# A change to a kernel

A Trainium2 kernel in raw Bass. Each change is traced through the code before it is run; then its result is given, and at the end why.

## The inputs

From the reference program:

~~~python
D_MODEL = 2048
BATCH = 1
SEQ = 256
DEPTH = 2
HEAD_DIM = 128
D_MIX = D_MODEL
A_VDIM = 2 * HEAD_DIM
A_HEADS = (D_MIX // 2) // A_VDIM
B_HEADS = (D_MIX // 4) // HEAD_DIM
C_HEADS = (D_MIX // 4) // HEAD_DIM
IDX_HEADS = 16
IDX_DIM = 128
D_FF = 4 * D_MODEL
N_BUCKETS = 32
MAX_DISTANCE = 128
N_BIAS_HEADS = A_HEADS + C_HEADS
TOPK_CAP = 256
Q_BLOCK = 128
ALPHA = (2 * DEPTH) ** 0.25
INIT_BETA = (8 * DEPTH) ** -0.25
LN_EPS = 1e-5
RMS_EPS = 1e-5
NEG_INF = -1e30
SPLIT_SIZES = [
    A_HEADS * 2 * HEAD_DIM,
    A_HEADS * 2 * HEAD_DIM,
    A_HEADS * A_VDIM,
    B_HEADS * HEAD_DIM,
    B_HEADS * HEAD_DIM,
    B_HEADS * HEAD_DIM,
    C_HEADS * HEAD_DIM,
    C_HEADS * HEAD_DIM,
    C_HEADS * HEAD_DIM,
    IDX_HEADS * IDX_DIM,
    IDX_DIM,
    IDX_HEADS,
]
N_IN = sum(SPLIT_SIZES)
SPLIT_POINTS = [int(v) for v in np.cumsum(SPLIT_SIZES)[:-1]]
kernel_name = 'hybrid_diff_stickbreak_dsa_deepnorm'
_drawn_inputs = setup_inputs
def setup_inputs(seed: int = 0) -> dict:
    key = jax.random.key(seed)
    ks = jax.random.split(key, 16)
    f32 = jnp.float32
    x = jax.random.normal(ks[0], (BATCH, SEQ, D_MODEL), f32)
    w_in = jax.random.normal(ks[1], (DEPTH, D_MODEL, N_IN), f32) * D_MODEL ** -0.5
    w_out = jax.random.normal(ks[2], (DEPTH, D_MIX, D_MODEL), f32) * (D_MIX ** -0.5 * INIT_BETA)
    lam_vecs = jax.random.normal(ks[3], (DEPTH, 4, HEAD_DIM), f32) * 0.1
    a_norm_g = 1.0 + 0.02 * jax.random.normal(ks[4], (DEPTH, A_VDIM), f32)
    b_norm_g = 1.0 + 0.02 * jax.random.normal(ks[5], (DEPTH, B_HEADS * HEAD_DIM), f32)
    c_norm_g = 1.0 + 0.02 * jax.random.normal(ks[6], (DEPTH, C_HEADS * HEAD_DIM), f32)
    idx_k_norm_g = 1.0 + 0.02 * jax.random.normal(ks[7], (DEPTH, IDX_DIM), f32)
    idx_k_norm_b = 0.02 * jax.random.normal(ks[8], (DEPTH, IDX_DIM), f32)
    ln1_g = 1.0 + 0.02 * jax.random.normal(ks[9], (DEPTH, D_MODEL), f32)
    ln1_b = 0.02 * jax.random.normal(ks[10], (DEPTH, D_MODEL), f32)
    w_up = jax.random.normal(ks[11], (DEPTH, D_MODEL, D_FF), f32) * D_MODEL ** -0.5
    w_down = jax.random.normal(ks[12], (DEPTH, D_FF, D_MODEL), f32) * (D_FF ** -0.5 * INIT_BETA)
    ln2_g = 1.0 + 0.02 * jax.random.normal(ks[13], (DEPTH, D_MODEL), f32)
    ln2_b = 0.02 * jax.random.normal(ks[14], (DEPTH, D_MODEL), f32)
    rel_bias = 0.2 * jax.random.normal(ks[15], (N_BUCKETS, N_BIAS_HEADS), f32)
    return {'x': x, 'w_in': w_in, 'w_out': w_out, 'lam_vecs': lam_vecs,
            'a_norm_g': a_norm_g, 'b_norm_g': b_norm_g, 'c_norm_g': c_norm_g,
            'idx_k_norm_g': idx_k_norm_g, 'idx_k_norm_b': idx_k_norm_b,
            'ln1_g': ln1_g, 'ln1_b': ln1_b, 'w_up': w_up, 'w_down': w_down,
            'ln2_g': ln2_g, 'ln2_b': ln2_b, 'rel_bias': rel_bias}
def setup_inputs(seed=0):
    import zlib
    import numpy as np
    out = dict(_drawn_inputs(seed))
    spreads = {}
    factors = {'a_norm_g': 7.092, 'b_norm_g': 7.67, 'c_norm_g': 6.163, 'idx_k_norm_b': 2.836}
    for name, (base, spread) in spreads.items():
        noise = np.random.default_rng([zlib.crc32(name.encode()), seed]).standard_normal(out[name].shape)
        drawn = base * np.exp(spread * noise) if base else spread * noise
        out[name] = __import__('jax').numpy.asarray(drawn.astype(out[name].dtype))
    for name, factor in factors.items():
        out[name] = (out[name] * factor).astype(out[name].dtype)
    return out
~~~

## The kernel

This version passes the check below. Parts that the changes do not touch are left out, as marked.

~~~python
import math
from contextlib import ExitStack
import concourse.bass as bass
import numpy as np
from concourse import mybir
F32 = mybir.dt.float32
F32R = mybir.dt.float32r
ALU = mybir.AluOpType
ACT = mybir.ActivationFunctionType
AX_X = mybir.AxisListType.X
P = 128
LN_EPS = 1e-5
RMS_EPS = 1e-5
NEG_INF = -1e30
TAKEN = -3e38
N_BUCKETS = 32
MAX_DISTANCE = 128
IDX_HEADS = 16
TOPK_CAP = 256
COLS = 512
# ... lines 21 to 27 stand in the diff
    if dist < half:
        return max(dist, 0)
    f = np.float32
    large = half + int(f(np.log(f(dist) / f(half))) / f(math.log(MAX_DISTANCE / half)) * f(N_BUCKETS - half))
    return min(large, N_BUCKETS - 1)
def build(nc, x, w_in, w_out, lam_vecs, a_norm_g, b_norm_g, c_norm_g, idx_k_norm_g, idx_k_norm_b,
          ln1_g, ln1_b, w_up, w_down, ln2_g, ln2_b, rel_bias, out):
    _, SEQ, D = x.shape
    DEPTH, _, N_IN = w_in.shape
    D_FF = w_up.shape[2]
    HD = lam_vecs.shape[2]
    N_BIAS = rel_bias.shape[1]
    A_HEADS = D // 2 // (2 * HD)
    TOP_K = min(TOPK_CAP, SEQ // 4)
    SCALE = HD ** -0.5
    IDX_SCALE = IDX_HEADS ** -0.5 * HD ** -0.5
    ALPHA = (2 * DEPTH) ** 0.25
    LAM_INIT = [0.8 - 0.6 * math.exp(-0.3 * layer) for layer in range(DEPTH)]
    KT = D // P
    UNITS = KT // PAIR
    TT = SEQ // P
    HC = COLS // P
    LOAD = 4
    LOADS = KT // LOAD
    assert (D, SEQ, TT, HD, A_HEADS, KT, UNITS) == (2048, 256, 2, P, 4, 16, 8) and TOP_K % 8 == 0
    at_ = np.cumsum([0, 2 * A_HEADS * HD, 2 * A_HEADS * HD, 2 * A_HEADS * HD] + [D // 4] * 6
                    + [IDX_HEADS * HD, HD, IDX_HEADS]).tolist()
    A_Q, A_K, A_V, B_Q, B_K, B_V, C_Q, C_K, C_V, I_Q, I_K, I_W, END = at_
    assert END == N_IN
    KW = END - I_K
    IDX_CHUNKS = IDX_HEADS // HC
    KINDS = ["C", "A", "A", "B"]
    G = len(KINDS)
    MIX_ROWS = [3 * D // 4 // P, 0, D // 4 // P, D // 2 // P]
    PROJ = [("token", C_V, COLS), ("token", I_K, KW)] + [("feature", I_Q + i * COLS, COLS) for i in range(IDX_CHUNKS)]
    IKW, IDX0 = 1, 2
    QCH, KCH, VCH = [], [], []
    for g, (q0, k0, v0) in enumerate([(C_Q, C_K, C_V), (A_Q, A_K, A_V), (A_Q + COLS, A_K + COLS, A_V + COLS), (B_Q, B_K, B_V)]):
        QCH.append(len(PROJ))
        KCH.append(len(PROJ) + 1)
        PROJ += [("feature", q0, COLS), ("feature", k0, COLS)]
        VCH.append(0 if g == 0 else len(PROJ))
        if g > 0:
            PROJ.append(("token", v0, COLS))
    SOFT = [KCH[g] + 1 for g in range(G)]
    N_PROJ = len(PROJ)
    N_OUT = D // COLS
    OUT0 = N_PROJ
    MLP0 = OUT0 + N_OUT
    QUARTERS = D_FF // D
    UPS = D // COLS
    Q_CHUNKS = UPS + N_OUT
    NC = MLP0 + QUARTERS * Q_CHUNKS
    LAST_OUT, LAST_DOWN = MLP0 - 1, NC - 1
    DOWN_LAST0 = NC - N_OUT
    ALL = DEPTH * NC
    KIND, WIDTH = [], []
    for layer in range(DEPTH):
        KIND += [k for k, _, _ in PROJ] + ["token"] * N_OUT
        WIDTH += [w for _, _, w in PROJ] + [COLS] * (NC - N_PROJ)
        for quarter in range(QUARTERS):
            KIND += ["token" if quarter == 0 and j == 0 else "feature" for j in range(UPS)] + ["token"] * N_OUT
    CLOSING = [c % NC in (LAST_OUT, LAST_DOWN) for c in range(ALL)]
    OPENING = [c > 0 and c % NC in (0, MLP0) for c in range(ALL)]
    BANKS, USES, used = [], [], [0] * HC
    order = list(range(HC))
    for kind in KIND:
        BANKS.append(list(order) if kind == "feature" else order[:TT])
        USES.append(list(used))
        for b in BANKS[-1]:
            used[b] += 1
        if kind == "token":
            order = order[TT:] + order[:TT]
    FEATS = [sum(k == "feature" for k in KIND[:c]) for c in range(ALL)]
    UPS_BEFORE = [sum(KIND[d] == "feature" and d % NC >= MLP0 for d in range(c)) for c in range(ALL)]
# ... lines 103 to 109 stand in the diff
        return TT * p + t + 1
    def norm_count(n, t, j):
        return 2 * LOADS * n + LOADS * t + j + 1
    def hidden_count(layer, quarter, k):
        n = k + 1 if quarter > 0 else TT if k < HC else TT + k - HC + 1
        return layer * HID_L + (quarter * KT - (HC - TT) if quarter > 0 else 0) + n
    with ExitStack() as ctx:
        def sb(name, shape, dt=F32):
            return ctx.enter_context(nc.sbuf_tensor(name, shape, dt))
        def sem(name):
            return ctx.enter_context(nc.semaphore(name))
        raw = sb("raw", [P, KT, COLS])
        w_hi = sb("w_hi", [P, RING * PAIR, COLS], F32R)
        w_lo = sb("w_lo", [P, RING * PAIR, COLS], F32R)
        act_a = sb("act_a", [P, KT, 2, SEQ], F32R)
        act_b = sb("act_b", [P, KT, 2, SEQ], F32R)
        y = sb("y", [P, TT, D])
        q_t = sb("q_t", [P, HC, SEQ])
        k_t = sb("k_t", [P, HC, SEQ])
        v_r = sb("v_r", [P, TT, COLS])
        half = sb("half", [P, HC, SEQ])
        bias = sb("bias", [P, N_BIAS, SEQ])
        gains = sb("gains", [P, 2 * HD + 2 * (D // 4) + 2 * HD])
        work = sb("work", [P, 9 * COLS])
        ikw = sb("ikw", [P, TT, KW])
        k_idx_t = sb("k_idx_t", [P, SEQ])
        score = sb("score", [P, 3 * P])
        best = sb("best", [P, TT, 8])
        causal = sb("causal", [P, SEQ])
        ident = sb("ident", [P, P])
        later = sb("later", [P, P])
        below = sb("below", [P, P])
        ones = sb("ones", [P, P])
        eps = sb("eps", [P, 1])
        lam = sb("lam", [P, 2])
        neg_lam = sb("neg_lam", [P, 1])
        neg_init = sb("neg_init", [P, DEPTH])
        one_less = sb("one_less", [P, DEPTH])
        stats = sb("stats", [P, TT, LOADS, 6])
        mv = sb("mv", [P, TT, 2])
        seed = sb("seed", [P, 4])
        seed_ln = sb("seed_ln", [P, 4])
        var = sb("var", [P, 4])
        step = sb("step", [P, 4])
        rstd = sb("rstd", [P, 4])
        nmr = sb("nmr", [P, TT])
        sumsq = sb("sumsq", [P, 4])
        neg_max = sb("neg_max", [P, TT, HC])
        denom = sb("denom", [P, TT, HC])
        r_den = sb("r_den", [P, TT, HC])
        pw = ctx.enter_context(nc.psum_tensor("pw", [P, HC, COLS], F32))
        pa = ctx.enter_context(nc.psum_tensor("pa", [P, HC, COLS], F32))
        skew = nc.dram_tensor("skew", [P * N_BIAS, 3 * P], F32, kind="Internal").ap()
        g_a, g_b, g_c = gains[:, 0:2 * HD], gains[:, 256:768], gains[:, 768:1280]
        g_ik, b_ik = gains[:, 1280:1408], gains[:, 1408:1536]
        s_all = work[:, 0:1536]
# ... lines 166 to 194 left out
        xt_ps = sem("xt_ps")
        a_hi = sem("a_hi")
# ... lines 197 to 237 left out
        ones_set = sem("ones_set")
# ... lines 239 to 245 left out
        lam_exp = sem("lam_exp")
        dve_step = sem("dve_step")
        act_step = sem("act_step")
        stored = sem("stored")
        N_CONSTS = 4
        class Steps:
            def __init__(self, eng, semaphore):
                self.eng, self.sem, self.n = eng, semaphore, 0
            def did(self, ins):
                ins.then_inc(self.sem, 1)
                self.n += 1
            def wait(self):
                self.eng.wait_ge(self.sem, self.n)
        def unit_hi(c, u):
            if CLOSING[c] and u < RING:
                return act_a[:, LOAD * u:LOAD * u + PAIR].rearrange("p k a t -> p k (a t)")
            if OPENING[c] and u >= RING:
                return act_b[:, LOAD * (u - RING):LOAD * (u - RING) + PAIR].rearrange("p k a t -> p k (a t)")
            return w_hi[:, u % RING * PAIR:(u % RING + 1) * PAIR, 0:WIDTH[c]]
        def unit_lo(c, u):
            if CLOSING[c] and u < RING:
                return act_a[:, LOAD * u + PAIR:LOAD * (u + 1)].rearrange("p k a t -> p k (a t)")
            if OPENING[c] and u >= RING:
                return act_b[:, LOAD * (u - RING) + PAIR:LOAD * (u - RING + 1)].rearrange("p k a t -> p k (a t)")
            return w_lo[:, u % RING * PAIR:(u % RING + 1) * PAIR, 0:WIDTH[c]]
        def before_unit(c, u):
            if CLOSING[c]:
                if u < RING:
                    return (c - N_OUT if c % NC == LAST_OUT else c - N_OUT, UNITS - 1)
                return c - 1, u
            if OPENING[c] and u >= RING:
                return c - 1, UNITS - 1
            if u >= RING:
                return c, u - RING
            return c - 1, u if c > 0 and OPENING[c - 1] else u + RING
        x_v = x.rearrange("o (t p) n -> p (o t) n", p=P)
        block = ctx.enter_context(nc.Block())
        @block.sync
        def _(sp):
            in_v = w_in.rearrange("l (k p) n -> l p k n", p=P)
            out_v = w_out.rearrange("l (k p) n -> l p k n", p=P)
            up_v = w_up.rearrange("l (k p) (q n) -> l q p k n", p=P, q=QUARTERS)
            down_v = w_down.rearrange("l (q k p) n -> l q p k n", p=P, q=QUARTERS)
            def load(c, s, src):
                if c > 0:
                    sp.wait_ge(lo_ready, (c - 1) * UNITS + LOAD // PAIR * (s + 1))
                nc.sync.dma_start(raw[:, LOAD * s:LOAD * (s + 1), 0:WIDTH[c]], src).then_inc(landed[s], 16)
            def load_gains(layer):
                if layer > 0:
                    sp.wait_ge(rows_ready, TT * G * layer)
                for dst, src in ((g_a, a_norm_g), (g_b, b_norm_g), (g_c, c_norm_g), (g_ik, idx_k_norm_g), (b_ik, idx_k_norm_b)):
                    nc.sync.dma_start(dst, src[layer:layer + 1, :].broadcast_to([P, src.shape[1]])).then_inc(gains_landed, 16)
                nc.sync.dma_start(lam_in, lam_vecs.rearrange("l m d -> l (m d)")[layer:layer + 1, :].broadcast_to([P, 4 * HD])) \
                    .then_inc(lam_landed, 16)
            _, col0, width0 = PROJ[0]
            def load_x(p):
                cols = slice(PIECES[p][0] * P, PIECES[p][1] * P)
# ... lines 303 to 310 stand in the diff
                if u in (1, 3, 5):
                    load_x(2 + u // 2)
            for layer in range(DEPTH):
                for c, (_, col, width) in enumerate(PROJ):
                    for s in range(LOADS):
                        if layer == 0 and c == 0:
                            continue
                        load(layer * NC + c, s, in_v[layer, :, LOAD * s:LOAD * (s + 1), col:col + width])
                    if layer == 0 and c == IDX0:
                        load_gains(0)
                for n in range(N_OUT):
                    for s in range(LOADS):
                        k = MIX_ROWS[s]
                        load(layer * NC + OUT0 + n, s, out_v[layer, :, k:k + LOAD, n * COLS:(n + 1) * COLS])
                for quarter in range(QUARTERS):
                    for j in range(Q_CHUNKS):
                        w, n = (up_v, j) if j < UPS else (down_v, j - UPS)
                        for s in range(LOADS):
                            load(layer * NC + MLP0 + quarter * Q_CHUNKS + j, s,
                                 w[layer, quarter, :, LOAD * s:LOAD * (s + 1), n * COLS:(n + 1) * COLS])
                    if quarter == 0 and layer + 1 < DEPTH:
                        load_gains(layer + 1)
            out_x = out.rearrange("o (t p) n -> p (o t) n", p=P)
            for t in range(TT):
                for j in range(LOADS):
                    cols = slice(j * COLS, (j + 1) * COLS)
                    sp.wait_ge(out_ready[t][j], 1)
                    nc.sync.dma_start(out_x[:, t, cols], y[:, t, cols]).then_inc(stored, 16)
            sp.wait_ge(stored, 16 * LOADS * TT)
        @block.gpsimd
        def _(pool):
            n_step = 0
            def mask(dst, cols, compare, base, mult, step_, fill, init):
                nonlocal n_step
                nc.gpsimd.memset(dst, init).then_inc(pool_step, 1)
                n_step += 1
                pool.wait_ge(pool_step, n_step)
                return nc.gpsimd.affine_select(out=dst, in_=dst, compare_op=compare, fill=fill, base=base,
                                               pattern=[[step_, cols]], channel_multiplier=mult)
            mask(ident[:], P, ALU.is_equal, 0, 1, -1, 0.0, 1.0).then_inc(consts, 1)
            mask(later[:], P, ALU.is_gt, 0, 1, -1, 0.0, 1.0).then_inc(consts, 1)
            mask(below[:], P, ALU.is_gt, 0, -1, 1, 0.0, 1.0).then_inc(consts, 1)
            mask(causal[:], SEQ, ALU.is_ge, P, 1, -1, NEG_INF, 0.0).then_inc(consts, 1)
            table = score[:, 0:N_BUCKETS * N_BIAS]
            nc.gpsimd.dma_start(table, rel_bias.rearrange("(o b) h -> o (b h)", o=1).broadcast_to([P, N_BUCKETS * N_BIAS])) \
                .then_inc(setup_dma, 16)
            pool.wait_ge(setup_dma, 16)
            table_v = table.rearrange("p (b h) -> p h b", h=N_BIAS)
            by_j = [bucket_of(SEQ - 1 - j) for j in range(3 * P)]
            j0 = 0
            for j in range(1, 3 * P + 1):
                if j == 3 * P or by_j[j] != by_j[j0]:
                    b = by_j[j0]
                    last = nc.gpsimd.tensor_copy(vec[:, :, j0:j], table_v[:, :, b:b + 1].broadcast_to([P, N_BIAS, j - j0]))
                    j0 = j
            last.then_inc(pool_step, 1)
            n_step += 1
# ... lines 368 to 399 left out
        def _(pe):
# ... lines 401 to 403 left out
            def feature_unit(c, u):
                hi, lo = unit_hi(c, u), unit_lo(c, u)
                pe.wait_ge(lo_ready, c * UNITS + u + 1)
                for n, b in enumerate(BANKS[c]):
# ... lines 408 to 410 left out
                    for i in range(PAIR):
                        k = PAIR * u + i
                        nc.tensor.matmul(pw[:, b, :], hi[:, i, cols], act_a[:, k].rearrange("p a t -> p (a t)"),
                                         start=(k == 0), stop=False)
                    for i in range(PAIR):
                        k = PAIR * u + i
                        last = nc.tensor.matmul(pw[:, b, SEQ:2 * SEQ], lo[:, i, cols], act_a[:, k, 0, :],
# ... lines 418 to 422 left out
            def token_k(c, u, t, src, i):
# ... lines 424 to 426 left out
                nc.tensor.matmul(pw[:, b, 0:width], x_hi, hi[:, i, :], start=(k == 0), stop=False)
                nc.tensor.matmul(pw[:, b, 0:width], x_hi, lo[:, i, :], start=False, stop=False)
                return nc.tensor.matmul(pw[:, b, 0:width], x_lo, hi[:, i, :], start=False, stop=(k == KT - 1))
# ... lines 430 to 443 left out
            def turn_first(p, t):
                pe.wait_ge(x_landed[p], 16)
                n = TT * p + t
                if n >= HC:
                    pe.wait_ge(a_ready, n - HC + 1)
                k0, k1 = PIECES[p]
                for k in range(k0, k1):
                    last = nc.tensor.transpose(pa[:, n % HC, (k - k0) * P:(k - k0 + 1) * P], y[:, t, k * P:(k + 1) * P], ident[:])
                last.then_inc(xt_ps, 1)
            def turn_x(e, t, j):
# ... lines 454 to 456 left out
                for i in range(HC):
                    last = nc.tensor.transpose(pa[:, j, i * P:(i + 1) * P],
                                               y[:, t, (HC * j + i) * P:(HC * j + i + 1) * P], ident[:])
                last.then_inc(xt_ps, 1)
            def turn_hidden(layer, t):
                pe.wait_ge(rows_relu, TT * layer + t + 1)
                for i in range(HC):
                    last = nc.tensor.transpose(pa[:, t, i * P:(i + 1) * P], hidden_rows[:, t, i * P:(i + 1) * P], ident[:])
# ... lines 465 to 468 left out
            def turn_k_idx(layer):
                pe.wait_ge(kidx_ready, layer + 1)
                for t in range(TT):
                    last = nc.tensor.transpose(pa[:, 3, t * P:(t + 1) * P], ikw[:, t, 0:HD], ident[:])
                last.then_inc(kidx_ps, 1)
            def row_products(keys, done):
                for h in range(HC):
                    last = nc.tensor.matmul(pa[:, 0, h * P:(h + 1) * P], q_t[:, h, 0:P], keys(h)[:, 0:P], start=True, stop=True)
                last.then_inc(done, 1)
                for h in range(HC):
                    last = nc.tensor.matmul(pa[:, 1 + h // 2, h % 2 * SEQ:(h % 2 + 1) * SEQ], q_t[:, h, P:SEQ], keys(h),
# ... lines 480 to 488 left out
            def scores(layer, g):
# ... lines 490 to 497 left out
                for h in range(HC):
                    nc.tensor.matmul(pa[:, h // 2, h % 2 * SEQ:(h % 2 + 1) * SEQ], k_t[:, h, 0:P], q_t[:, h, :],
                                     start=True, stop=True)
                for h in range(HC):
                    last = nc.tensor.matmul(pa[:, 2, h * P:(h + 1) * P], k_t[:, h, P:SEQ], q_t[:, h, P:SEQ],
                                            start=True, stop=True)
                last.then_inc(z_ps, 1)
            def log_after(layer):
                pe.wait_ge(keep_ready, layer + 1)
                keep1 = top[:, 1024:1536].rearrange("p (h t) -> p h t", h=HC)
                for b in range(2):
                    nc.tensor.matmul(pa[:, b, :], later[:], top[:, b * COLS:(b + 1) * COLS], start=True, stop=False)
                    nc.tensor.matmul(pa[:, b, :].rearrange("p (h t) -> p h t", h=2)[:, :, P:SEQ], ones[:],
                                     keep1[:, 2 * b:2 * b + 2, :], start=False, stop=True)
                nc.tensor.matmul(pa[:, 2, :], later[:], top[:, 1024:1536], start=True, stop=True).then_inc(after_ps, 1)
            def turn_probs(layer, g):
                heads = HC if KINDS[g] == "C" else 2
                for t in range(TT):
# ... lines 516 to 521 left out
                    for i in range(heads * (t + 1)):
                        h, kt = divmod(i, t + 1)
                        last = nc.tensor.transpose(pa[:, t + i // HC, i % HC * P:(i % HC + 1) * P],
                                                   src[:, h, kt * P:(kt + 1) * P], ident[:])
                    last.then_inc(pt_ps, 1)
            def attend(layer, g):
# ... lines 528 to 534 left out
                for t in range(TT):
                    if kind != "B":
                        pe.wait_ge(pt_sb, N_SOFT * layer + TT * g + t + 1)
                    for h in range(heads):
                        for kt in range(t + 1):
# ... lines 540 to 544 left out
                            last = nc.tensor.matmul(pa[:, t, h * width:(h + 1) * width], p_t,
                                                    v_r[:, kt, h * width:(h + 1) * width], start=(kt == 0), stop=(kt == t))
                    last.then_inc(o_ps, 1)
            def turn_rows(layer, g):
                for t in range(TT):
                    pe.wait_ge(rows_ready, TT * (G * layer + g) + t + 1)
                    for i in range(HC):
                        last = nc.tensor.transpose(pa[:, 2 + t, i * P:(i + 1) * P], rows[:, t, i * P:(i + 1) * P], ident[:])
# ... lines 553 to 578 left out
            def mixer(layer):
                for lc in range(MLP0):
# ... lines 581 to 586 left out
                        continue
                    for u in range(UNITS):
                        if c == 0:
                            p = [k0 <= PAIR * u < k1 for k0, k1 in PIECES].index(True)
                            pe.wait_ge(a_ready, first_count(p, TT - 1))
                        if lc == OUT0 and u % 2 == 0:
                            pe.wait_ge(mix_ready, TT * G * layer + u + 2)
                        if KIND[c] == "feature":
                            feature_unit(c, u)
                        elif c == 0 and u == 0:
                            pe.wait_ge(first_k_lo, 1)
                            for t in range(TT):
                                token_k(c, u, t, act_a, 0)
                            pe.wait_ge(lo_ready, 1)
                            for t in range(TT):
                                last = token_k(c, u, t, act_a, 1)
                            last.then_inc(unit_free, 1)
                        else:
                            token_unit(c, u, act_a if lc < OUT0 else act_b)
                        for p, at in enumerate(TURN_AT):
                            if c == 0 and u == at:
                                for t in range(TT):
                                    turn_first(p, t)
                        if (lc, u) == (IKW + 1, 4):
                            turn_k_idx(layer)
                        if IDX0 < lc <= IDX0 + IDX_CHUNKS and u == 1:
                            index_logits(layer, lc - 1 - IDX0)
                        for g in range(G):
                            v = SOFT[g]
                            if (lc, u) == (v + 1, 0) and KINDS[g] != "B":
                                turn_probs(layer, g)
                            if (lc, u) == (v + 1, 2):
                                attend(layer, g)
                            if (lc, u) == (v + 1, 4):
                                turn_rows(layer, g)
                            if (lc, u) == (v, 1):
                                scores(layer, g)
                            if KINDS[g] == "B" and (lc, u) == (v, 6):
                                log_after(layer)
            def mlp(layer):
                for quarter in range(QUARTERS):
                    for j in range(Q_CHUNKS):
                        c = layer * NC + MLP0 + quarter * Q_CHUNKS + j
                        if OPENING[c]:
                            open_block(c, 2 * layer + 1)
                            continue
                        if CLOSING[c]:
                            close_block(c, 2 * layer + 2)
                            continue
                        for u in range(UNITS):
                            if j < UPS:
                                feature_unit(c, u)
                                if (quarter, j, u) == (0, 1, 1):
                                    turn_hidden(layer, 1)
                                continue
                            if j == UPS:
                                pe.wait_ge(b_ready, hidden_count(layer, quarter, PAIR * u + 1))
# ... lines 644 to 656 stand in the diff
        @block.scalar
        def _(act):
            steps = Steps(act, act_step)
            nc.scalar.preload_act_table_set("natural_log_exp_and_others")
            def split_hi(c, u):
                if c == 0:
                    if u > 0:
                        act.wait_ge(first_landed[u], 16)
                elif u % (LOAD // PAIR) == 0:
                    act.wait_ge(landed[u * PAIR // LOAD], 16 * c)
                before, v = before_unit(c, u)
                if before >= 0 and v < UNITS - 1:
                    act.wait_ge(unit_free, before * (UNITS - 1) + v + 1)
                elif before >= 0:
                    b = BANKS[before][-1]
                    act.wait_ge(bank_full[b], USES[before][b] + 1)
                i = 0
                if c == 0 and u == 0:
                    act.wait_ge(first_k_landed, 16)
                    i = 1
                    nc.scalar.activation(unit_hi(c, u)[:, 0:1, :], raw[:, 0:1, 0:WIDTH[c]], ACT.Copy).then_inc(first_k_hi, 1)
                    act.wait_ge(first_landed[0], 16)
                nc.scalar.activation(unit_hi(c, u)[:, i:PAIR, :], raw[:, PAIR * u + i:PAIR * (u + 1), 0:WIDTH[c]], ACT.Copy) \
                    .then_inc(hi_ready, 1)
            def copy_halves(c):
                for n, b in enumerate(BANKS[c]):
                    act.wait_ge(bank_full[b], USES[c][b] + 1)
                    nc.scalar.activation(half[:, n, :], pw[:, b, SEQ:2 * SEQ], ACT.Copy).then_inc(half_copied, 1)
            def hidden_hi(c):
                k0 = HC * ((c % NC - MLP0) % Q_CHUNKS)
                for n in range(HC):
                    act.wait_ge(hid_ready, HC * UPS_BEFORE[c] + n + 1)
                    nc.scalar.activation(act_b[:, k0 + n, 0, :], hidden[:, n, :], ACT.Copy).then_inc(b_hi, 1)
            def turned_hidden_hi(layer, t):
                act.wait_ge(ht_ps, TT * layer + t + 1)
                nc.scalar.activation(act_b[:, 0:HC, 0, t * P:(t + 1) * P], pa[:, t, :].rearrange("p (i t) -> p i t", i=HC),
                                     ACT.Copy).then_inc(b_hi, 1)
            def take_first(p, t):
                act.wait_ge(xt_ps, first_count(p, t))
                k0, k1 = PIECES[p]
                nc.scalar.activation(act_a[:, k0:k1, 0, t * P:(t + 1) * P],
# ... lines 698 to 704 stand in the diff
                        split_hi(0, u)
            def take_x(e, t, j):
                act.wait_ge(xt_ps, x_count(e, t, j))
                nc.scalar.activation(act_a[:, HC * j:HC * (j + 1), 0, t * P:(t + 1) * P],
                                     pa[:, j, :].rearrange("p (i t) -> p i t", i=HC), ACT.Copy).then_inc(a_hi, 1)
            def power(dst, ln, src, scale):
                steps.did(nc.scalar.activation(ln, src, ACT.Ln, bias=eps[:], scale=scale))
                steps.wait()
                return nc.scalar.activation(dst, ln, ACT.Exp, scale=-0.5)
            def index_relu(layer, i):
                for t in range(TT):
                    n = TT * (IDX_CHUNKS * layer + i) + t + 1
                    act.wait_ge(idx_ps, n)
                    if i > 0:
                        act.wait_ge(idx_added, n - TT)
                    lo, hi = (0, 1) if t == 0 else (1, 3)
                    nc.scalar.activation(s_all[:, lo * COLS:hi * COLS], pa[:, lo:hi, :].rearrange("p b n -> p (b n)"), ACT.Relu) \
                        .then_inc(idx_relu, 1)
            def exps(layer, g, t):
                act.wait_ge(logits_ready, N_SOFT * layer + TT * g + t + 1)
                s = (S0, S1)[t]
                for h in range(HC):
                    last = nc.scalar.activation(s[:, h, :], s[:, h, :], ACT.Exp, bias=neg_max[:, t, h:h + 1],
                                                accum_out=denom[:, t, h:h + 1])
                last.then_inc(exp_done, 1)
            def copy_probs(layer, g):
                heads = HC if KINDS[g] == "C" else 2
                for t in range(TT):
                    act.wait_ge(pt_ps, N_SOFT * layer + TT * g + t + 1)
                    n = heads * P * (t + 1)
                    o = heads * P * t
                    nc.scalar.activation(mid[:, o:o + n], pa[:, t:HC, :].rearrange("p b n -> p (b n)")[:, 0:n], ACT.Copy) \
                        .then_inc(pt_sb, 1)
            def stick_abs(layer):
                act.wait_ge(z_ps, layer + 1)
                nc.scalar.activation(mid, pa[:, 0:3, :].rearrange("p b n -> p (b n)"), ACT.Abs, scale=SCALE).then_inc(z_abs, 1)
            def stick_log1p(layer):
                act.wait_ge(z_abs, layer + 1)
                steps.did(nc.scalar.activation(mid, mid, ACT.Exp, scale=-1.0))
                steps.wait()
                nc.scalar.activation(mid, mid, ACT.Ln, bias=1.0).then_inc(log1p_done, 1)
            def stick_exp(layer):
                act.wait_ge(log_a, layer + 1)
                nc.scalar.activation(mid, mid, ACT.Exp).then_inc(a_exp, 1)
            def square_sums(layer, g):
                kind = KINDS[g]
                for t in range(TT):
                    act.wait_ge(o_ps, TT * (G * layer + g) + t + 1)
                    if kind == "C":
                        act.wait_ge(rows_scaled, TT * layer + t + 1)
                    for h in range(2 if kind == "A" else 1):
                        w = COLS // 2 if kind == "A" else COLS
                        src = (rows if kind == "C" else pa)[:, t, h * w:(h + 1) * w]
                        steps.did(nc.scalar.activation(junk[:, t * COLS + h * w:t * COLS + (h + 1) * w], src, ACT.Square,
                                                       accum_out=sumsq[:, 2 * t + h:2 * t + h + 1]))
                steps.wait()
                if kind == "A":
# ... lines 762 to 764 left out
            def take_rows(layer, g):
                for t in range(TT):
                    act.wait_ge(ot_ps, TT * (G * layer + g) + t + 1)
                    nc.scalar.activation(act_b[:, HC * g:HC * (g + 1), 0, t * P:(t + 1) * P],
                                         pa[:, 2 + t, :].rearrange("p (i t) -> p i t", i=HC), ACT.Copy).then_inc(mix_hi, 1)
# ... lines 770 to 803 left out
            def mixer(layer):
                for lc in range(MLP0):
# ... lines 806 to 815 left out
                    for u in range(UNITS):
# ... lines 817 to 824 left out
                        if (lc, u) == (IDX0 + 1, 0):
                            act.wait_ge(kidx_ps, layer + 1)
                            nc.scalar.activation(k_idx_t[:], pa[:, 3, 0:SEQ], ACT.Copy).then_inc(kidx_sb, 1)
# ... lines 828 to 880 left out
        def _(dve):
# ... lines 882 to 891 left out
                                    unit_hi(c, u)[:, 0:1, :].bitcast(F32), ALU.subtract).then_inc(first_k_lo, 1)
                dve.wait_ge(hi_ready, c * UNITS + u + 1)
                V.tensor_tensor(unit_lo(c, u)[:, i:PAIR, :], raw[:, PAIR * u + i:PAIR * (u + 1), 0:WIDTH[c]],
                                unit_hi(c, u)[:, i:PAIR, :].bitcast(F32), ALU.subtract).then_inc(lo_ready, 1)
            def full(c, b):
                dve.wait_ge(bank_full[b], USES[c][b] + 1)
            def add_halves(c, dst):
                for n, b in enumerate(BANKS[c]):
                    dve.wait_ge(half_copied, HC * FEATS[c] + n + 1)
                    V.tensor_tensor(dst[:, n, :], pw[:, b, 0:SEQ], half[:, n, :], ALU.add).then_inc(bank_free[b], 1)
            def take_values(c, t):
                b = BANKS[c][t]
                full(c, b)
                V.tensor_copy(v_r[:, t, :], pw[:, b, :]).then_inc(bank_free[b], 1)
            def take_hidden(c):
                k0 = HC * ((c % NC - MLP0) % Q_CHUNKS)
                layer, quarter = c // NC, (c % NC - MLP0) // Q_CHUNKS
                for n, b in enumerate(BANKS[c]):
                    dve.wait_ge(half_copied, HC * FEATS[c] + n + 1)
                    V.tensor_tensor(hidden[:, n, :], pw[:, b, 0:SEQ], half[:, n, :], ALU.add).then_inc(bank_free[b], 1)
                    dve.wait_ge(bank_free[b], USES[c][b] + 1)
                    V.scalar_tensor_tensor(out=hidden[:, n, :], in0=hidden[:, n, :], scalar=0.0, in1=hidden[:, n, :],
                                           op0=ALU.max, op1=ALU.mult).then_inc(hid_ready, 1)
                for n in range(HC):
                    k = k0 + n
                    dve.wait_ge(b_hi, hidden_count(layer, quarter, k))
                    V.tensor_tensor(act_b[:, k, 1, :], hidden[:, n, :], act_b[:, k, 0, :].bitcast(F32), ALU.subtract) \
                        .then_inc(b_ready, 1)
            def take_hidden_rows(c, t):
                b = BANKS[c][t]
                full(c, b)
                did(V.tensor_scalar(hidden_rows[:, t, :], pw[:, b, :], 0.0, None, ALU.max))
                steps.wait()
                V.tensor_tensor(hidden_rows[:, t, :], hidden_rows[:, t, :], pw[:, b, :], ALU.mult).then_inc(bank_free[b], 1)
                dve.wait_ge(bank_free[b], USES[c][b] + 1)
                dve.sem_inc(rows_relu, 1)
            def turned_hidden_lo(layer, t):
                dve.wait_ge(b_hi, HID_L * layer + t + 1)
                V.tensor_tensor(act_b[:, 0:HC, 1, t * P:(t + 1) * P], pa[:, t, :].rearrange("p (i t) -> p i t", i=HC),
                                act_b[:, 0:HC, 0, t * P:(t + 1) * P].bitcast(F32), ALU.subtract).then_inc(b_ready, 1)
            def add_to_y(c, n, t, with_stats):
                first = c % NC < MLP0 + Q_CHUNKS
                b = BANKS[c][t]
                full(c, b)
                piece = y[:, t, n * COLS:(n + 1) * COLS]
                if first:
                    V.scalar_tensor_tensor(out=piece, in0=piece, scalar=ALPHA, in1=pw[:, b, :], op0=ALU.mult, op1=ALU.add) \
                        .then_inc(bank_free[b], 1)
                else:
                    V.tensor_tensor(piece, piece, pw[:, b, :], ALU.add).then_inc(bank_free[b], 1)
                if with_stats:
                    dve.wait_ge(bank_free[b], USES[c][b] + 1)
                    did(V.bn_stats(stats[:, t, n, :], piece))
            def take_first_lo(p, t):
                dve.wait_ge(a_hi, first_count(p, t))
                k0, k1 = PIECES[p]
                V.tensor_tensor(act_a[:, k0:k1, 1, t * P:(t + 1) * P],
# ... lines 949 to 955 stand in the diff
                        split_lo(0, u)
            def take_x_lo(e, t, j):
                dve.wait_ge(a_hi, x_count(e, t, j))
                V.tensor_tensor(act_a[:, HC * j:HC * (j + 1), 1, t * P:(t + 1) * P],
                                pa[:, j, :].rearrange("p (i t) -> p i t", i=HC),
                                act_a[:, HC * j:HC * (j + 1), 0, t * P:(t + 1) * P].bitcast(F32), ALU.subtract) \
                    .then_inc(a_ready, 1)
            def refine(lo, hi, src, scale, eps_value):
                did(V.tensor_scalar(var[:, lo:hi], src, scale, eps_value, ALU.mult, ALU.add))
                did(V.tensor_tensor(step[:, lo:hi], seed[:, lo:hi], seed[:, lo:hi], ALU.mult))
                steps.wait()
                did(V.tensor_tensor(step[:, lo:hi], step[:, lo:hi], var[:, lo:hi], ALU.mult))
                steps.wait()
                did(V.tensor_scalar(step[:, lo:hi], step[:, lo:hi], -0.5, 1.5, ALU.mult, ALU.add))
                steps.wait()
                did(V.tensor_tensor(rstd[:, lo:hi], step[:, lo:hi], seed[:, lo:hi], ALU.mult))
                steps.wait()
            def aggregate(t):
                steps.wait()
                V.bn_aggr(mv[:, t, :], stats[:, t, :, :].rearrange("p a b -> p (a b)")).then_inc(var_ready, 1)
            def scales(n, t):
                dve.wait_ge(ln_seed, TT * n + t + 1)
                refine(t, t + 1, mv[:, t, 1:2], 1.0, LN_EPS)
                V.scalar_tensor_tensor(out=nmr[:, t:t + 1], in0=mv[:, t, 0:1], scalar=-1.0, in1=rstd[:, t:t + 1],
                                       op0=ALU.mult, op1=ALU.mult).then_inc(rstd_ready, 1)
            def gain(n, t, j):
                cols = slice(j * COLS, (j + 1) * COLS)
                dve.wait_ge(ln_landed, 32 * (n + 1))
                dve.wait_ge(centred, norm_count(n, t, j))
                V.tensor_tensor(y[:, t, cols], y[:, t, cols], ln_g[:, cols], ALU.mult).then_inc(gained, 1)
            def last_gain(n, t, j):
                cols = slice(j * COLS, (j + 1) * COLS)
                dve.wait_ge(var_ready, TT * n + t + 1)
                V.scalar_tensor_tensor(out=y[:, t, cols], in0=y[:, t, cols], scalar=mv[:, t, 0:1], in1=ln_g[:, cols],
                                       op0=ALU.subtract, op1=ALU.mult).then_inc(gained, 1)
            def last_offset(n, t, j):
                cols = slice(j * COLS, (j + 1) * COLS)
                dve.wait_ge(gained, norm_count(n, t, j))
                V.scalar_tensor_tensor(out=y[:, t, cols], in0=y[:, t, cols], scalar=rstd[:, t:t + 1], in1=ln_b[:, cols],
                                       op0=ALU.mult, op1=ALU.add).then_inc(out_ready[t][j], 1)
            def lambda_sums(layer):
                dve.wait_ge(lam_landed, 16 * (layer + 1))
                did(V.tensor_tensor(lam_products, lam_pairs[:, :, 0, :], lam_pairs[:, :, 1, :], ALU.mult))
                steps.wait()
                V.tensor_reduce(lam[:], lam_products, AX_X, ALU.add).then_inc(lam_sum, 1)
            def lambda_value(layer):
                dve.wait_ge(lam_exp, layer + 1)
                did(V.tensor_scalar(neg_lam[:], lam[:, 1:2], lam[:, 0:1], neg_init[:, layer:layer + 1],
                                    ALU.subtract, ALU.add))
            def take_ikw(c):
                for t in range(TT):
                    b = BANKS[c][t]
                    full(c, b)
                    V.tensor_copy(ikw[:, t, :], pw[:, b, 0:KW]).then_inc(bank_free[b], 1)
                    dve.wait_ge(bank_free[b], USES[c][b] + 1)
                    did(V.bn_stats(stats[:, t, 0, :], ikw[:, t, 0:HD]))
                steps.wait()
# ... lines 1013 to 1059 left out
            def logits(layer, g, t):
# ... lines 1061 to 1064 left out
                ps = pa[:, 0, :] if t == 0 else pa[:, 1:3, :].rearrange("p b n -> p (b n)")
# ... lines 1066 to 1093 left out
            def scale_rows(layer, g):
                did(V.reciprocal(r_den[:].rearrange("p t h -> p (t h)"), denom[:].rearrange("p t h -> p (t h)")))
                steps.wait()
                for t in range(TT):
                    dve.wait_ge(o_ps, TT * (G * layer + g) + t + 1)
                    V.tensor_tensor(rows[:, t, :].rearrange("p (h d) -> p h d", h=HC),
                                    pa[:, t, :].rearrange("p (h d) -> p h d", h=HC),
                                    r_den[:, t, :].unsqueeze(2).broadcast_to([P, HC, HD]), ALU.mult).then_inc(rows_scaled, 1)
            def finish_rows(layer, g):
# ... lines 1103 to 1110 left out
                for t in range(TT):
                    parts = 2 if kind == "A" else 1
                    w = COLS // parts
                    for h in range(parts):
                        src = (rows if kind == "C" else pa)[:, t, h * w:(h + 1) * w]
# ... lines 1116 to 1120 left out
            def take_rows_lo(layer, g):
                for t in range(TT):
                    dve.wait_ge(mix_hi, TT * (G * layer + g) + t + 1)
                    V.tensor_tensor(act_b[:, HC * g:HC * (g + 1), 1, t * P:(t + 1) * P],
                                    pa[:, 2 + t, :].rearrange("p (i t) -> p i t", i=HC),
# ... lines 1126 to 1128 left out
            def stick_scale(layer):
                dve.wait_ge(z_abs, layer + 1)
                did(V.tensor_scalar(s_all, pa[:, 0:3, :].rearrange("p b n -> p (b n)"), SCALE, None, ALU.mult))
# ... lines 1132 to 1144 left out
            def stick_log_a(layer):
                dve.wait_ge(after_ps, layer + 1)
                V.tensor_tensor(mid, mid, pa[:, 0:3, :].rearrange("p b n -> p (b n)"), ALU.subtract).then_inc(log_a, 1)
# ... lines 1148 to 1278 left out
            V.memset(ones[:], 1.0).then_inc(ones_set, 1)
# ... lines 1280 to 1316 left out
~~~

## The check

Each version is built for the chip and then run in the instruction-level simulator with its race detector on. The run must end, and the outputs must be finite and agree with the reference within bounds. A version can fail by a data race, a semaphore race, a deadlock, NaN or inf, wrong values, a read of memory that it has not written, or a refusal by the build. The simulator fills memory that was never written with NaN and refuses most reads of bytes that still belong to an earlier tile.

## Change 1, to the kernel above

~~~diff
--- before.py
+++ after.py
@@ -21,7 +21,7 @@
 PAIR = 2
 RING = 4
 WARM = 9
-WARM_FIRST = 6
+WARM_FIRST = 4
 AHEAD = 2
 def bucket_of(dist):
     half = N_BUCKETS // 2
@@ -103,7 +103,8 @@
     HID_L = QUARTERS * KT - (HC - TT)
     N_SOFT = (G - 1) * TT
     PIECES = [(0, PAIR)] + [(PAIR, HC)] + [(HC * j, HC * (j + 1)) for j in range(1, LOADS)]
-    TURN_AT = [None, 0, 0, 2, 4]
+    TURN_AT = [None, None, 0, 2, 4]
+    FIRST_SPLITS = [(0,), (1, 2), (3, 4), (5, 6), (7,)]
     def x_count(e, t, j):
         return TT * len(PIECES) + 2 * LOADS * (e - 1) + LOADS * t + j + 1
     def first_count(p, t):
@@ -303,8 +304,8 @@
                 nc.sync.dma_start(y[:, :, cols], x_v[:, :, cols]).then_inc(x_landed[p], 16)
             load_x(0)
             nc.sync.dma_start(raw[:, 0:1, :], in_v[0, :, 0:1, col0:col0 + width0]).then_inc(first_k_landed, 16)
+            load_x(1)
             nc.sync.dma_start(raw[:, 1:PAIR, :], in_v[0, :, 1:PAIR, col0:col0 + width0]).then_inc(first_landed[0], 16)
-            load_x(1)
             for u in range(1, UNITS):
                 ks = slice(PAIR * u, PAIR * (u + 1))
                 nc.sync.dma_start(raw[:, ks, :], in_v[0, :, ks, col0:col0 + width0]).then_inc(first_landed[u], 16)
@@ -644,13 +645,14 @@
                             token_unit(c, u, act_b)
             def warm(n):
                 for _ in range(n):
-                    nc.tensor.matmul(pa[:, HC - 1, 0:P], ones[:], ones[:], start=True, stop=True)
+                    nc.tensor.matmul(pw[:, HC - 1, 0:P], ones[:], ones[:], start=True, stop=True)
             pe.wait_ge(ones_set, 1)
             warm(WARM)
             pe.wait_ge(consts, 1)
-            for t in range(TT):
-                turn_first(0, t)
-            warm(WARM_FIRST)
+            for p in range(2):
+                for t in range(TT):
+                    turn_first(p, t)
+                warm(WARM_FIRST)
             for layer in range(DEPTH):
                 mixer(layer)
                 mlp(layer)
@@ -698,7 +700,7 @@
                                      pa[:, (TT * p + t) % HC, 0:(k1 - k0) * P].rearrange("p (i t) -> p i t", i=k1 - k0),
                                      ACT.Copy).then_inc(a_hi, 1)
             def first_chunk():
-                for p, units in enumerate([(0,), (1,), (2, 3, 4), (5, 6), (7,)]):
+                for p, units in enumerate(FIRST_SPLITS):
                     for t in range(TT):
                         take_first(p, t)
                     for u in units:
@@ -949,7 +951,7 @@
                                 pa[:, (TT * p + t) % HC, 0:(k1 - k0) * P].rearrange("p (i t) -> p i t", i=k1 - k0),
                                 act_a[:, k0:k1, 0, t * P:(t + 1) * P].bitcast(F32), ALU.subtract).then_inc(a_ready, 1)
             def first_chunk():
-                for p, units in enumerate([(0,), (1,), (2, 3, 4), (5, 6), (7,)]):
+                for p, units in enumerate(FIRST_SPLITS):
                     for t in range(TT):
                         take_first_lo(p, t)
                     for u in units:
~~~

### Trace

1. Hunks in order.
 - `WARM_FIRST` goes from 6 to 4: the count of dummy matmuls per `warm(WARM_FIRST)` call.
 - `TURN_AT` becomes `[None, None, 0, 2, 4]`: piece 1 is no longer transposed inside the unit loop. `FIRST_SPLITS = [(0,), (1, 2), (3, 4), (5, 6), (7,)]` is new.
 - The sync queue: `load_x(1)` moves ahead of the `raw[:, 1:PAIR, :]` load. Buffers `y` and `raw`; semaphores `x_landed[1]`, `first_landed[0]`.
 - `warm` writes `pw[:, HC - 1, 0:P]` (pw bank 3) in place of pa bank 3. The prologue runs pieces 0 and 1 through `turn_first`, each followed by `warm(4)`. Banks pa 0 to 3, pw 3; semaphore `xt_ps`.
 - ACT and DVE `first_chunk` loops take `FIRST_SPLITS`; unit 2 moves from piece 2's group to piece 1's. Touches `w_hi`, `w_lo`, `hi_ready`, `lo_ready`.

2. `WARM_FIRST` and the matmul operands. `nc.tensor.matmul(pw[:, HC - 1, 0:P], ones[:], ones[:], start=True, stop=True)` writes 128 fp32 columns, 512 bytes of a 2 KiB bank. The operand `ones` is written by `V.memset(ones[:], 1.0).then_inc(ones_set, 1)`, and `pe.wait_ge(ones_set, 1)` stands before the first `warm`. The output lies in PSUM, which is TensorE's only target. Legal. No semaphore is incremented by warm, so a changed count disturbs no wait.

3. Can a leftover in pw bank 3 spoil a sum? Order begins as [0, 1, 2, 3]. Chunk 0 is `("token", C_V, COLS)`, so BANKS[0] = [0, 1], and the order becomes [2, 3, 0, 1]. Chunk 1 is `("token", I_K, KW)`, BANKS[1] = [2, 3], with KW = 128 + 16 = 144. Bank 3 is therefore first taken by chunk 1, t = 1. `start=(k == 0)` stands on its first matmul over columns 0:144. The Trainium skill's PSUM page says that a first matmul clears the has_written bits of the whole bank over the quadrants written and then overwrites its outputs. Columns 0:128, holding the warm value 128.0, are overwritten, and 128:144 as well. The later `start=False` matmuls add to that. The sum is clean.

4. Can another engine meet the warm writes in pw bank 3? All warm calls precede `mixer(0)` in the PE stream. Readers of pw go through `full(c, b)` or `act.wait_ge(bank_full[b], ...)`, with USES + 1 of the chunk, or on DVE through `half_copied`, which ACT increments after that wait. The first reader of bank 3 is chunk 1's `take_ikw`, which waits for bank_full[3], incremented by matmuls issued later than the warms. The TensorE page states that MATMULs start and complete in program order, so the warms are finished by then. Some DVE lines (1148 to 1278) are left out; no printed line touches pw earlier. Closed for the printed code.

5. The prologue's bank use. `turn_first(p, t)` has n = 2p + t: piece 0 gives n = 0, 1 in pa banks 0, 1; piece 1 gives n = 2, 3 in banks 2, 3. `if n >= HC` (4) is false for all four, so no a_ready wait. Is bank 2 or 3 in use by anyone? Those are first uses in the printed code, and with warm moved to pw nothing else writes pa bank 3 before them. The old placement would have collided here: `warm(4)` after `turn_first(1, 1)` would overwrite bank 3 while ACT's `take_first(1, 1)` reads it. The move to pw removes exactly that, as `pw[:, HC - 1, 0:P]` shows.

6. Do transposes read landed data? `pe.wait_ge(x_landed[p], 16)` precedes each read of `y`. PIECES[0] = (0, 2), PIECES[1] = (2, 4); each piece has its own semaphore `x_landed[p]`, so no other DMA can meet the wait. `ident` is guarded by `pe.wait_ge(consts, 1)`, the first of the masks. The prologue now also waits on x_landed[1] before unit 0. Can that DMA depend on PE? `load_x(1)` follows two unconditional `dma_start` calls with no printed `wait_ge` between. No cycle.

7. Sync reorder. `load_x(1)` writes y columns 256:512, and the raw load writes `raw[:, 1:2]`: disjoint, each with its own semaphore. The loop still issues load_x(2), (3), (4) at u = 1, 3, 5. All five pieces load exactly once.

8. xt_ps order. PE now issues turns p = 0, 1 in the prologue, then p = 2 at u = 0, p = 3 at u = 2, p = 4 at u = 4. The values are 1 to 10 in sequence; `first_count(p, t)` = 2p + t + 1 agrees: (1, 0) gives 3, (4, 1) gives 10. `None == u` is never true, so piece 1 is not turned twice.

9. Reuse of pa banks. n = 4 waits a_ready >= 1, n = 5 waits 2, n = 6 and 7 wait 3 and 4, n = 8 and 9 wait 5 and 6. a_ready is incremented by `take_first_lo` on reading the bank, and that waits `a_hi`, incremented by ACT after its read. DVE takes pieces in order, so count m means turn m - 1 is read by both. Banks 0 to 3 are safe on each reuse.

10. Is there a cycle among ACT, DVE and PE with the new split grouping? By hand:
 - p = 0: ACT takes xt_ps 1, 2, splits unit 0; DVE gives a_ready 2, first_k_lo, lo_ready 1.
 - p = 1: ACT takes xt_ps 3, 4, already issued by the prologue; splits 1 and 2. `before_unit(0, 2)` gives (-1, ...), so there is no unit_free wait; the only data waits are first_landed[1] and [2]. DVE gives a_ready 4, lo_ready 3.
 - PE unit 0 needs a_ready 2 and lo_ready 1, then turns p = 2 with a_ready 1, 2. Unit 1 (k = 2, piece 1) needs a_ready 4, lo_ready 2.
 - p = 2: ACT takes xt_ps 5, 6, splits 3, then 4; unit 4 maps to (0, 0) and waits unit_free 1, incremented after unit 0, which needs none of this.
 - PE unit 2 (k = 4, piece 2) needs a_ready 6 and lo_ready 3; DVE makes a_ready 6 before split 3. Then p = 3 is turned, a_ready 3, 4 met.
 - PE unit 3 needs lo_ready 4. Unit 4 (k = 8, piece 3) needs a_ready 8, reached after splits 3 and 4, and then lo_ready 5, already given.

11. The tail. ACT p = 3 takes xt_ps 7, 8, turned after unit 2; splits 5 and 6 wait unit_free 2 and 3, from units 1 and 2. After unit 4 PE turns p = 4 with a_ready 5, 6. Unit 5 needs lo_ready 6. ACT p = 4 takes xt_ps 9, 10; split 7 waits unit_free 4 from unit 3. PE unit 6 (k = 12, piece 4) needs a_ready 10 and lo_ready 7; unit 7 needs lo_ready 8. Every wait is fed by something earlier. No deadlock.

12. Counts. The splits concatenate to units 0 to 7 once each, on both engines, in order, so `c * UNITS + u + 1` still names its own unit. ACT and DVE use the same list. Unit 2 occupies ring slot 2, rows 4:6 of w_hi and w_lo, whose next writer is unit 6, waiting unit_free 3. `raw` for later chunks waits on `lo_ready`, unaltered. Names: FIRST_SPLITS is defined in `build`, visible in both closures.

13. Weighing. No step found a fault. The riskiest new access is the early transpose of piece 1 into pa bank 3 with a warm burst behind it; `pw[:, HC - 1, 0:P]` takes the warm out of pa, and chunk 1's `start=(k == 0)` erases what it leaves. What remains open is only code not printed. The forecast is that the version passes.

Verdict before the run: it passes the check (chance of passing: 93 in 100).

### Result

The version passed the check.

## Why change 1 passed

A near version failed with a data race:

~~~text
PsumBankConflict: PSUM bank conflict (core 0): Activation READ(pa) and the earlier PE WRITE(pa) both use PSUM bank 7, partitions 0-31, and nothing orders them: the earlier instruction is PE instruction #25 and engine Activation is only synchronized with PE instructions through #21.
Prior Instruction I-1098 :  PE Matmult out=[dt.float32@pa_set+1536:[[2048, 128], [1, 128]]] in=[dt.float32@ones_set:[[128, 128], [1, 128]], dt.float32@ones_set:[[128, 128], [1, 128]]] start_tensor_calc=True stop_tensor_calc=True tile_size=(128, 128) tile_position=(0, 0) 
[cut]
~~~

From that version to this one:

~~~diff
--- before.py
+++ after.py
@@ -646,5 +646,5 @@
             def warm(n):
                 for _ in range(n):
-                    nc.tensor.matmul(pa[:, HC - 1, 0:P], ones[:], ones[:], start=True, stop=True)
+                    nc.tensor.matmul(pw[:, HC - 1, 0:P], ones[:], ones[:], start=True, stop=True)
             pe.wait_ge(ones_set, 1)
             warm(WARM)
~~~

The place most likely to break is the dummy matmul burst right after `turn_first(1, 1)`. That turn has n = 2·1 + 1 = 3, so its transposes fill pa bank 3, and `last.then_inc(xt_ps, 1)` makes xt_ps 4. `take_first(1, 1)` on ScalarE waits only for that 4 and then reads the bank. `warm(WARM_FIRST)` is issued after that increment, so the wait for 4 does not cover it.

The near version kept `pa[:, HC - 1, 0:P]` in `warm`, the same pa bank 3. Its message names PE instruction #25 and a ScalarE that is synchronized through #21. Counting PE matmuls from 1 fits: 9 warm, 4 transposes (13), 4 warm (17), 4 transposes (21), 4 warm (25). So #21 is the last transpose of `turn_first(1, 1)` and #25 the last warm. The reading instruction is cut from the message, but #21 signals the xt_ps 4 that `take_first(1, 1)` waits for, and that call reads pa bank 3.

The rule comes from the message: two engines on one bank and partitions need an order. The Trainium skill's PSUM page agrees, calling this a collision per bank and quadrant.

`pw[:, HC - 1, 0:P]` moves the burst to a bank first read by `take_ikw`, which waits on `bank_full` from later matmuls. Chunk 1's `start=(k == 0)` overwrites the 128.0 left there.

On a chip. No chip run of this version is shown, and a pass in the simulator leaves that open.

The trace in hindsight. The forecast was right. Step 5 decided it: it named the collision that the old placement would have made in pa bank 3, and the near version's message confirms that the burst and a ScalarE read were unordered. Steps 3 and 4 closed the new bank. The recount agrees: KW is 144, the turns give xt_ps 1 to 10, and reuse waits are a_ready 1 to 6.

The pass settles, for the simulator, step 4's doubt about the left-out DVE lines. Steps 10 and 11 assumed `unit_free` increments in `token_unit`, whose lines are left out; the run ended, so no deadlock came of it.

To carry over. When PE work that increments no semaphore is placed after a signalled PSUM write, check that its output bank is not the one the signalled reader is about to read, and that whatever it leaves in its own bank is overwritten by a `start=True` matmul before use.
